# A change to a kernel

A Trainium2 kernel in raw Bass. Each change is traced through the code before it is run; then its result is given, and at the end why.

## The inputs

From the reference program:

~~~python
D_MODEL = 1024
BATCH = 1
SEQ = 256
DEPTH = 1
CHUNK = 64
N_MEM = 256
EPS = 1e-6
SB_HEADS = 8
SB_HEAD_DIM = 64
SB_WIDTH = SB_HEADS * SB_HEAD_DIM
SB_Q_BLOCK = 128
GDN_HEADS = 4
GDN_HEAD_DIM = 128
GDN_WIDTH = GDN_HEADS * GDN_HEAD_DIM
CONV_WIDTH = 4
X_HEADS = 4
X_HEAD_DIM = D_MODEL // X_HEADS
PEER_HEADS = 8
PEER_KEYS = 128
PEER_EXPERTS = PEER_KEYS * PEER_KEYS
PEER_TOPK = 16
PEER_QDIM = 256
PEER_TOKEN_BLOCK = 128
IN_SPLIT_SIZES = (SB_WIDTH, SB_WIDTH, SB_WIDTH, GDN_WIDTH, GDN_WIDTH, GDN_WIDTH, GDN_WIDTH,
                  GDN_HEADS, GDN_HEADS, D_MODEL, D_MODEL)
IN_COLS = 3 * SB_WIDTH + 4 * GDN_WIDTH + 2 * GDN_HEADS + 2 * D_MODEL
GLA_HEADS = 4
GLA_DK = 128
GLA_DV = 128
GLA_LOWRANK = 16
GLA_TAU = 16.0
GLA_QK = GLA_HEADS * GLA_DK
GLA_V = GLA_HEADS * GLA_DV
SGU_GROUPS = 4
SGU_GROUP_DIM = 128
SGU_BLOCK = 128
SGU_W = SGU_GROUPS * SGU_GROUP_DIM
PEER_DKEY = 256
PEER_NKEYS = 128
PEER_EXPERTS_2 = PEER_NKEYS * PEER_NKEYS
def setup_inputs(seed=0):
    out = dict(first_inputs(seed))
    for name, value in second_inputs(seed + 1).items():
        if name != "x":
            out[name + "_2"] = value
    return out
def setup_inputs(seed=0):
    import zlib
    import numpy as np
    out = dict(_drawn_inputs(seed))
    spreads = {}
    factors = {'g_cross': 3.327,
     'g_mem': 2.79,
     'gla_norm_g_2': 67.424,
     'sgu_ln_g_2': 154.462,
     'sgu_ln_b_2': 156.218,
     'sgu_b_2': 74.261,
     'g_peer': 3.065,
     'norm2_g_2': 21.175}
    for name, (base, spread) in spreads.items():
        noise = np.random.default_rng([zlib.crc32(name.encode()), seed]).standard_normal(out[name].shape)
        drawn = base * np.exp(spread * noise) if base else spread * noise
        out[name] = __import__('jax').numpy.asarray(drawn.astype(out[name].dtype))
    for name, factor in factors.items():
        out[name] = (out[name] * factor).astype(out[name].dtype)
    return out
~~~

## The kernel

This version passes the check below. Parts that the changes do not touch are left out, as marked.

~~~python
import numpy as np
import concourse.bass as bass
from concourse import mybir
from contextlib import ExitStack
F32 = mybir.dt.float32
F32R = mybir.dt.float32r
U32 = mybir.dt.uint32
ALU = mybir.AluOpType
ACT = mybir.ActivationFunctionType
AX = mybir.AxisListType
D = 1024
WR = 4
UR = 8
FD = 640
RAW_COLS = 512
# ... lines 16 to 21 stand in the diff
NEG = -1e30
(C_ID, C_L, C_UI, C_US, C_NLI, C_N1, C_NEG, C_M1, C_M1T, C_LC, C_SG, C_IOTA, C_END) = (
# ... lines 24 to 56 left out
        self.handle, self.by, self.count, self.values = handle, by, 0, {}
    def up(self, *step):
        self.count += self.by
        self.values[step] = self.count
        return self.handle, self.by
    def at(self, *step):
        return self.handle, self.values.get(step, 1) if Signal.counting else self.values[step]
    def now(self):
        return self.handle, self.count
class Ring:
# ... lines 67 to 78 left out
    def index(self, use):
        return (self.turn.get(use, 0) if Signal.counting else self.turn[use]) % len(self.places)
# ... lines 81 to 96 left out
    def wait_ge(self, *a):
        return self
    def then_inc(self, *a):
        return self
    def matmul(self, *a, **k):
        return self
# ... lines 103 to 114 left out
T_GATHER = {1: (351, 1.75), 2: (1268, 2.0)}
# ... lines 116 to 122 stand in the diff
LATER = 91
def dense_beat(l, c):
    return T_DENSE[l][0] + T_DENSE[l][1] * c
def dense_act(l, n):
    return dense_beat(l, 4 * n + 3) + 1
def gate_out(l, t, j):
    return T_GATE[l, t][0] + T_GATE[l, t][1] * (j + 1) + 1.4
# ... lines 130 to 146 left out
    return FIRST_SCORE[j] if (l, t) == (1, 0) else sel_beat(l, t, j) + (-4 if j else 5)
# ... lines 148 to 153 stand in the diff
        sb = lambda name, shape, dt=F32: ctx.enter_context(nc.sbuf_tensor(name, shape, dt))
# ... lines 155 to 159 left out
        VH, VL = sb("v_hi", [128, 2, D - RAW_COLS], F32R), sb("v_lo", [128, 2, D - RAW_COLS], F32R)
        SPARE = sb("spare_sb", [128, 4 * RAW_COLS])
        AB0 = sb("ab_sb", [128, 1024])
        BIG = sb("big_sb", [128, 32768])
        WSH, WSL = sb("wsm_hi", [128, 128], F32R), sb("wsm_lo", [128, 128], F32R)
        CST = sb("cst_sb", [128, C_END * 128])
        VEC = sb("vec_sb", [128, V_END])
        X = sb("x_sb", [128, 2, D])
        NT = sb("nt_sb", [128, 4096])
# ... lines 169 to 173 left out
        ROW = sb("row_sb", [128, D])
        SUB = sb("sub_sb", [128, 2, 256])
        SM = sb("sm_sb", [128, 420])
        with ExitStack() as early:
            GL = early.enter_context(nc.sbuf_tensor("g_lo", [128, 2, 256], F32R))
# ... lines 179 to 182 left out
        H = sb("h_sb", [128, 128])
        with ExitStack() as early:
            GH = early.enter_context(nc.sbuf_tensor("g_hi", [128, 2, 256], F32R))
        EF = sb("ef_sb", [128, 2, 2, 128])
        NP = ctx.enter_context(nc.psum_tensor("bank_n", [128, 1024], F32))
        banks = [NP[:, 0:512], NP[:, 512:1024]] + [ctx.enter_context(nc.psum_tensor(f"bank{i}", [128, 512], F32)) for i in range(2, 8)]
# ... lines 189 to 239 left out
        GM = BIG[:, :].rearrange("p (b c t) -> p b c t", b=2, c=128)
        UB = [BIG[:, i * D:(i + 1) * D] for i in range(UR)]
# ... lines 242 to 248 left out
        TN = [tb3, ta3]
# ... lines 250 to 257 stand in the diff
        LSL = [NT[:, 0:FD], CST[:, C_US * 128:C_US * 128 + FD], CST[:, C_US * 128 + FD:C_US * 128 + 2 * FD]] + [
            SPARE[:, i * FD:(i + 1) * FD] for i in range(3)]
        sums = [[banks[0], banks[1]], [banks[4], banks[5]]]
        total = [sums[0][0][:, 0:D - FD], [sums[1][0][:, :], sums[1][1][:, :]]]
# ... lines 262 to 276 left out
        x_in, mem_in, w_in, kq_in, mq_in, tq_in, sub_in, u_in, ut_in, v_in, low_in, out_in = slots = [
            [landing(f"{n}{i}") for i in range(k)] for n, k in (
                ("x_in", 2), ("mem_in", 2), ("w_in", WR), ("kq_in", 4), ("mq_in", 4), ("tq_in", 4), ("sub_in", 6), ("u_in", UR), ("ut_in", DR), ("v_in", 6), ("low_in", 6), ("out", 2))]
        ring_a, ring_b, ring_c, ring_m = Ring(banks[2:4]), Ring(banks[4:6]), Ring(banks[6:8]), Ring(banks[0:2])
# ... lines 281 to 307 left out
        pooled = lambda k: k % POOLDOT == 1
        def sync_program(e):
# ... lines 310 to 334 left out
            def weights():
# ... lines 336 to 338 left out
                def up(t, half_, beats):
                    for n in range(2):
                        yield beats[n]
                        chunk(("up", 1, t, half_, n), UP[1, half_] + n, (mix_p, "up", 1, t, half_, n))
# ... lines 343 to 387 left out
                    yield from query(1, h, b)
# ... lines 389 to 395 stand in the diff
                    chunk(("in2", n), 58 + n, (split_v, "lo", ("in2", n)))
                def up(t, h, n):
                    chunk(("up", 2, t, h, n), UP[2, h] + n, (mix_p, "up", 2, t, h, n))
# ... lines 399 to 414 left out
                e.wait_ge(*proj_p.at("mm", ("in2", 15)))
# ... lines 416 to 432 left out
            def rows():
                yield 119.5
# ... lines 435 to 444 stand in the diff
                e.dma_start(WLR, a["wlr"]).then_inc(*wlr_in.up("all"))
                e.dma_start(SGB, a["sgub"]).then_inc(*sgub_in.up("all"))
                yield 1077
                e.wait_ge(*sel_p.at("s", 1, 1, 3))
                e.dma_start(SUB[:, 0, :], a["subk2"]).then_inc(*subk2_in.up("all"))
                yield 1136
# ... lines 451 to 457 stand in the diff
                    n = subkey_place(t, h)
# ... lines 459 to 465 left out
                e.wait_ge(*proj_p.at("mm", ("mv", 3)))
                for h in range(2, 6):
                    load(0, h)
                for t, h, b in ((0, 6, FIRST_SEL[0] + 12), (1, 4, T_SEL[1, 1][0] + 10)):
                    yield b
                    e.wait_ge(*sel_p.at("s", 1, t, 0))
                    load(t, h)
                    load(t, h + 1)
            def dense(l):
                for c in range(128):
                    yield dense_beat(l, c - DR) + 0.2 if c >= DR else (352, 1250)[l - 1]
                    if c == 0:
                        e.wait_ge(*proj_p.at("mm", ("mv", 3) if l == 1 else ("in2", 15)))
                    if c >= DR:
                        e.wait_ge(*dense_p.at("c", l, c - DR))
# ... lines 481 to 490 stand in the diff
                        if s - 6 < 128 - TAIL:
                            e.wait_ge(*val_v.at("vl", l, s - 6))
                        e.wait_ge(*val_p.at("whole", l, s - 6))
                    lo_ = FD if ts == (0,) else 0
# ... lines 495 to 501 stand in the diff
                                    X[:, t, h * 512:(h + 1) * 512]).then_inc(*out_in[t].up(h))
            in_turn(first(), weights(), weights2(), rows(), subkeys(), dense(1), values(1), dense(2), values(2), store())
            for t in range(2):
                e.wait_ge(*out_in[t].at(1))
        def tensor_program(e):
# ... lines 507 to 587 left out
            def gdn(t):
# ... lines 589 to 720 left out
            def row(what, l, ring, place, beat):
                yield beat
                for h in range(2):
                    bk = take(ring, ("row", what, l, h), (row_a, what, l, h))
                    if h == 0:
                        e.wait_ge(*row_in.at(what, l))
                    e.matmul(bk[:, :], cm(C_UI)[0:1, :], place[0:1, h * 512:(h + 1) * 512], start=True, stop=True).then_inc(*row_p.up(what, l, h))
# ... lines 728 to 805 left out
            def mixer1(t):
                if t == 0:
                    yield from up(1, 0, 0, OSB[0], (169.4, 172.8), [stick_a.at("out", 0, 1)])
                    yield from up(1, 0, 1, OG[0], (176.2, 179.6), [gdn_v.at(0, "og")])
                    yield from square(("sq", 1), 0, 213, mix_v.at("mg", 1, 0, 1))
                else:
                    yield from up(1, 1, 0, OSB[1], (288, 291.4), [stick_a.at("out", 1, 1)])
                    yield from up(1, 1, 1, OG[1], (295, 298.4), [gdn_v.at(1, "og")])
                    yield from square(("sq", 1), 1, 302, mix_v.at("mg", 1, 1, 1))
                yield from cross(t)
# ... lines 816 to 820 left out
            def peer_norm(l, t):
                b = {(1, 0): 294, (1, 1): 292 + LATER, (2, 0): 1234, (2, 1): 1280}[l, t]
                yield from transposed(ring_a, ("peer", l), t, N[:, t, :], (b, b + 0.8), "n3", norm_a)
            def queries(l, t):
# ... lines 825 to 838 left out
            def scores(l, t):
# ... lines 840 to 852 left out
            def experts(l, t):
                yield T_GATE[l, 1][0] - 5 if t else T_GATE[l, t][0] - 6
                bk = take(ring_c, ("et", l, t), (gate_v, "eq", l, 1, 31) if t else (gate_a, "et", l, 0))
                e.wait_ge(*sel_v.at("er", l, t, 3))
                for w in range(2):
                    i = e.transpose(hs(bk, w), EF[:, t, w, :], ident)
                i.then_inc(*gate_p.up("et", l, t))
            def dense(l):
                for c in range(128):
                    yield dense_beat(l, c)
                    if c % 4 == 0:
                        bk = take(ring_b, ("h", l, c // 4), (dense_a, "h", l, c // 4))
                        if c == 0:
                            e.wait_ge(*norm_a.at("tab", "peer", l, 1, 1))
                    e.wait_ge(*ut_in[c % DR].at(l, c))
                    for k in range(8):
                        i = e.matmul(hs(bk, c % 4), UT[:, c % DR, k * 128:(k + 1) * 128], TN[1][:, k, :], start=k == 0, stop=k == 7)
                    i.then_inc(*dense_p.up("c", l, c))
            def gates(l, t):
# ... lines 872 to 877 left out
                else:
                    e.wait_ge(*dot_v.at("mu", l, 7))
                e.transpose(bk[:, 0:128], GATE[:, 1, :] if t else H[:, :], ident).then_inc(*gate_p.up("at", l, t))
                for j in range(32):
                    yield T + dt * j + 2
                    place = ab[j % len(ab)]
                    bk = take(ring_a, ("gm", l, t, j), (gate_v if t and groups_before(l, j) else gate_a, "gm", l, t, j))
                    e.wait_ge(*gate_a.at("sc", l, t, j))
                    for n in range(4):
# ... lines 887 to 895 stand in the diff
                        for x in range(2):
                            take(ring_b, ("sums", l, x), (fin_v, "fin", l, 1, 1))
                    yield T_VAL[l][0] + T_VAL[l][1] * s - 0.5
                    e.wait_ge(*v_in[vslot(s)].at(l, s))
                    if s == 0:
                        e.wait_ge(*gate_a.at("gm", l, 1, 31))
# ... lines 902 to 913 stand in the diff
                        if part == 0:
                            e.wait_ge(*val_a.at("gh", l, s))
                        else:
                            e.wait_ge(*val_v.at(("", "gl", "vl")[part], l, s))
                        for w, t in enumerate(ts):
                            i = e.matmul(total[1][1] if t else total[0], x[:, w, :], y[:, b, (0 if t else FD - RAW_COLS):],
                                         start=part == 0 and s == 0, stop=False)
                        if part:
                            i.then_inc(*val_p.up(f"p{part}", l, s))
# ... lines 923 to 1001 left out
            def sgu(t):
                yield (1129, 1196)[t]
                bk = take(ring_c, ("sgu", t), (sgu_v, t, "yb"))
# ... lines 1005 to 1008 left out
                for g in range(4):
                    e.matmul(hs(bk, g), hs(XC, g), hs(SWT, g), start=True, stop=False)
# ... lines 1011 to 1018 stand in the diff
                    row("final", 2, ring_c, ROW, T_VAL[2][0] + 20))
        def scalar_program(e):
# ... lines 1021 to 1024 left out
            def squares(step, src, beats, ready):
                for h in range(2):
                    yield beats[h]
                    for r in ready[h]:
                        e.wait_ge(*r)
                    if h == 0 and norm_a.count:
                        e.wait_ge(*norm_a.now())
                    act(half(JUNK, h), half(src, h), ACT.Square, accum_out=small(1, "sq", *step, h)).then_inc(*norm_a.up("sq", *step, h))
# ... lines 1033 to 1044 left out
            def norm_mem():
                for t in range(2):
                    yield from squares(("mem", t), MN[:, t, :], (22 + t, 22.3 + t), [[mem_in[t].at("mem")], []])
            def split_one(use, beat):
                yield beat
                (wh, wl), free = (ring_s2 if second(use) else ring_s).take(use, (proj_p, "mm", use))
                for f in free:
                    e.wait_ge(*f)
# ... lines 1053 to 1061 stand in the diff
                e.wait_ge(*wsm_in.at("all"))
                copy(WSH[:, 0:64], WSM).then_inc(*split_a.up("wsm", 1))
# ... lines 1064 to 1147 left out
            def gdn(t):
# ... lines 1149 to 1250 left out
            def row(what, l, place, beat):
                yield beat
                for h in range(2):
                    e.wait_ge(*row_p.at(what, l, h))
                    copy(half(place, h), ring_c.place(("row", what, l, h))[:, :]).then_inc(*row_a.up(what, l, h))
            def mixer1(t):
# ... lines 1257 to 1286 left out
            def peer_norm(l, t):
# ... lines 1288 to 1300 left out
            def queries(l, t):
                for j in range(4):
                    yield turned_beat(l, t, j)
                    e.wait_ge(*sel_p.at("q", l, t, 2 * j + 1))
                    if j or t:
                        e.wait_ge(*sel_p.at("s", l, *((t, j - 1) if j else (0, 3))))
                    elif l == 2:
                        e.wait_ge(*sgu_p.at(1))
                    copy(SW[:, 0:512], ring_c.place(("q", l, t, j))[:, :]).then_inc(*sel_a.up("qt", l, t, j))
            def softmax(l, t):
                for j in range(4):
                    yield sel_beat(l, t, j) + 23
                    F = SV[:, j % 2, :]
                    e.wait_ge(*sel_v.at("nb", l, t, j))
                    for h in range(2):
                        act(GATE[:, t, j * 32 + h * 16:j * 32 + (h + 1) * 16], F[:, 192 + 16 * h:208 + 16 * h], ACT.Exp,
                            bias=F[:, 224 + h:225 + h], accum_out=F[:, 226 + h:227 + h]).then_inc(*sel_a.up("ge", l, t, j, h))
            def experts(l):
# ... lines 1319 to 1330 left out
            def dense(l):
# ... lines 1332 to 1349 left out
            def gates(l, t):
# ... lines 1351 to 1358 left out
                copy(GATE[:, t, :], ring_c.place(("at", l, t))[:, 0:128]).then_inc(*gate_a.up("at", l, t))
                e.wait_ge(*gate_a.now())
                def place_out(j):
                    done = groups_before(l, j) if t else 0
                    part = lying(l, done)[1]
                    if j == 0:
                        e.wait_ge(*sel_p.at("q", l, 1, 7))
                    if done < 32:
                        e.wait_ge(*gate_p.at("mm", l, t, j))
                        copy(GM[:, t, part, 4 * j:4 * j + 4], by_chunk(ring_a.place(("gm", l, t, j))[:, :])[:, part, :]).then_inc(*gate_a.up("gm", l, t, j))
                for j in range(32):
                    yield T + dt * j + 1
                    place = ab[j % len(ab)]
                    e.wait_ge(*gate_v.at("eq", l, t, j))
                    for n in range(4):
                        i = copy(hs(place, n), hs(place, n), GATE[:, t, 4 * j + n:4 * j + n + 1])
                    i.then_inc(*gate_a.up("sc", l, t, j))
                    if j:
                        yield gate_out(l, t, j - 1)
                        place_out(j - 1)
# ... lines 1379 to 1385 stand in the diff
                    if s > 1:
                        e.wait_ge(*val_p.at("p1", l, s - 2))
                        e.wait_ge(*val_v.at("vl", l, s - 2))
                    elif s == 0:
                        e.wait_ge(*dense_p.at("c", l, 127))
                    copy(VH[:, b, :], VSL[vslot(s)][:, RAW_COLS:D]).then_inc(*val_a.up("vh", l, s))
# ... lines 1392 to 1406 stand in the diff
                    yield from squares(("n2", t), X[:, t, :], (b, b + 0.6), [[norm_v.at("fin", 1, t, h)] for h in range(2)])
                    yield from hi(norm_a, ("n2",), T2[t], t, (1049.5 + 34 * t, 1050 + 34 * t), [norm_v.at("tab", "n2", t, h) for h in range(2)])
            def keys():
                for t in range(2):
                    for n in range(4):
                        yield ((1055, 1058.5, 1076.5, 1080), (1087.5, 1091, 1094.3, 1097.7))[t][n]
                        dst = (K2 if n < 2 else V2)[t][:, n % 2 * 256:n % 2 * 256 + 256]
                        bk = (ring_a if n < 2 else ring_b).place(("kv", n))
                        e.wait_ge(*kv_p.at("kv", n, t))
                        copy(dst, bk[:, t * 256:(t + 1) * 256]).then_inc(*kv_a.up(n, t))
# ... lines 1417 to 1437 left out
            def gla(t):
# ... lines 1439 to 1462 left out
                if t == 0:
                    yield at(1121)
                    e.wait_ge(*gla_p.at(t, "kv", 0))
                    copy(ST2, ring_c.place(("gla", t, "kv", 0))[:, :]).then_inc(*gla_a.up(t, "st", 0))
# ... lines 1467 to 1474 left out
            def sgu(t):
                yield (1122.5, 1189.5)[t]
                e.wait_ge(*sgu_v.at(t, "xc"))
# ... lines 1478 to 1484 stand in the diff
                    final(2, 0), final(2, 1))
        def vector_program(e):
            def tt(out, x, y, op):
                return e.tensor_tensor(out, x, y, op)
            def ts(out, x, s1, op0, s2=None, op1=None):
                return e.tensor_scalar(out, x, s1, s2, op0, op1) if op1 is not None else e.tensor_scalar(out, x, s1, None, op0)
            def stt(out, x, s, y, op0, op1):
                return e.scalar_tensor_tensor(out, x, s, y, op0, op1)
            def mean(step, beats):
# ... lines 1494 to 1496 left out
                ts(s0, s0, D * EPS, ALU.add).then_inc(*norm_v.up("s0", *step))
# ... lines 1498 to 1500 left out
                ts(m, s1, s0, ALU.add, 1.0 / D, ALU.mult).then_inc(*norm_v.up("ms", *step))
# ... lines 1502 to 1594 left out
            def gdn(t):
# ... lines 1596 to 1733 left out
            def mixer1(t):
# ... lines 1735 to 1742 left out
                for n in range(2):
# ... lines 1744 to 1754 left out
                    for h in (2 * n, 2 * n + 1):
                        ts(PP[t][:, h, :], PP[t][:, h, :], rc[:, h:h + 1], ALU.mult).then_inc(*cross_v.up("pn", t, h))
# ... lines 1757 to 1762 left out
            def weighted(what, l, t, dst, beats):
                for h in range(2):
                    yield beats[h]
                    if h == 0:
                        e.wait_ge(*norm_g.at(what, l, t))
                        e.wait_ge(*row_a.at("peer" if what == "peer" else "final", l, 1))
                    stt(half(dst, h), half(X[:, t, :], h), small(1, "r", what, l, t), half(ROW, h), ALU.mult, ALU.mult).then_inc(
                        *norm_v.up("n3" if what == "peer" else "fin", *(("peer",) if what == "peer" else ()), l, t, h))
            def peer_norm(l, t):
                b = {(1, 0): 288.6, (1, 1): 288.6 + LATER, (2, 0): 1232, (2, 1): 1278}[l, t]
# ... lines 1773 to 1779 stand in the diff
                S2 = SW[:, 512:1024]
# ... lines 1781 to 1783 left out
                for j in range(4):
# ... lines 1785 to 1794 left out
                    for v in range(4):
                        yield beat(v)
                        if v == 0:
                            e.wait_ge(*sel_p.at("s", l, t, j))
# ... lines 1799 to 1875 left out
            def experts(l):
                T, dt = T_DOT[l]
                for k in range(128):
                    g = UB[k % UR]
                    yield T + dt * k
                    if not pooled(k):
                        if k == 0:
                            e.wait_ge(*norm_a.at("np", l, 1))
                        e.wait_ge(*u_in[k % UR].at(l, k))
                        e.tensor_tensor_reduce(g, g, NP[:, :], 1.0, 0.0, ALU.mult, ALU.add, H[:, k:k + 1]).then_inc(*dot_v.up("dot", l, k))
            def weights(l):
                T, dt = T_DOT[l]
                for k in range(15, 128, 16):
                    yield T + dt * min(k + 9, 131)
                    hb = H[:, k - 15:k + 1]
                    e.wait_ge(*dot_a.at("act", l, k // 16))
                    e.wait_ge(*sel_v.at("gf", l, 0, k // 32))
                    tt(hb, hb, GATE[:, 0, k - 15:k + 1], ALU.mult).then_inc(*dot_v.up("mu", l, k // 16))
            def gates(l, t):
# ... lines 1895 to 1906 left out
                for j in range(32):
# ... lines 1908 to 1913 left out
                    elif j == 0:
                        e.wait_ge(*(gate_p.at("mm", l, 1, 31) if t == 0 else proj_p.at("mm", ("mv", 3) if l == 1 else ("in2", 15))))
                    tt(place.rearrange("p (w j c) -> p w j c", w=2, j=4), io.unsqueeze(1).unsqueeze(1).broadcast_to([128, 2, 4, 128]),
                       which[:, :, 4 * j:4 * j + 4].unsqueeze(3).broadcast_to([128, 2, 4, 128]), ALU.is_equal).then_inc(*gate_v.up("eq", l, t, j))
# ... lines 1918 to 1924 left out
            def dense(l):
                for n in range(32):
                    done, p = gates_before(l, n), dense_place(l, n)
                    yield dense_act(l, n) + (6 if l == 1 else 2.5)
                    if done:
                        e.wait_ge(*gate_a.at("gm", l, 1, done - 1))
                        e.wait_ge(*dense_a.at("h", l, n))
                        x = GM[:, 1, 4 * p:4 * p + 4, 0:4 * done]
                        tt(x, x, HB[n % 4][:, :, 0:4 * done], ALU.mult).then_inc(*dense_v.up("w", l, n))
# ... lines 1934 to 1946 stand in the diff
                    gh, gl = [x[:, b, 0:n * 128].rearrange("p (a t) -> p a t", a=n) for x in (GH, GL)]
                    e.wait_ge(*val_a.at("gh", l, s))
                    tt(gl, gs, f32(gh), ALU.subtract).then_inc(*val_v.up("gl", l, s))
# ... lines 1950 to 1960 stand in the diff
                yield 965
                e.wait_ge(*val_v.now())
# ... lines 1963 to 1965 left out
                tt(r4(SWT), r4(SWT), cm4(C_SG), ALU.mult).then_inc(*sgu_v.up("mask"))
# ... lines 1967 to 1972 stand in the diff
            def gla(t):
# ... lines 1974 to 1979 left out
                stt(s1, s1, 0.0, s0, ALU.min, ALU.subtract).then_inc(*gla_v.up(t, "la"))
# ... lines 1981 to 2018 left out
            def sgu(t):
# ... lines 2020 to 2029 left out
                ts(sm, sm, -1.0 / 512, ALU.mult).then_inc(*sgu_v.up(t, "mean"))
                e.wait_ge(*sgu_v.now())
                ts(XC, SV2[t], sm, ALU.add).then_inc(*sgu_v.up(t, "xc"))
                yield b + 5
                e.wait_ge(*sgu_a.at(t))
                ts(m, ss, 1.0 / 512, ALU.mult, EPS, ALU.add).then_inc(*sgu_v.up(t, "m"))
# ... lines 2036 to 2039 left out
                stt(XC, XC, r, LNR[:, 0:512], ALU.mult, ALU.mult).then_inc(*sgu_v.up(t, "xr"))
                e.wait_ge(*sgu_v.now())
                tt(XC, XC, LNR[:, 512:1024], ALU.add).then_inc(*sgu_v.up(t, "vn"))
# ... lines 2043 to 2046 left out
                else:
# ... lines 2048 to 2054 stand in the diff
        def gpsimd_program(e):
            def root(out, x, n):
                return e.tensor_tensor(out, x, vec(V_MHALF) if n == 1 else vec(V_MHALF).broadcast_to([128, n]), ALU.pow)
            def rstd(step, beat):
                yield beat
                e.wait_ge(*norm_v.at("ms", *step))
                root(small(1, "r", *step), small(1, "ms", *step), 1).then_inc(*norm_g.up(*step))
            def norms():
                yield 5.5
                e.wait_ge(*vec_in.at("all"))
                yield from rstd(("x", 0), 6)
                yield from rstd(("x", 1), 7)
                yield from rstd(("mem", 0), 24)
                yield from rstd(("mem", 1), 31)
                yield from rstd(("cross", 0), 229)
                yield from rstd(("peer", 1, 0), 290.5)
                yield from rstd(("cross", 1), 229 + LATER)
                yield from rstd(("peer", 1, 1), 290.5 + LATER)
                yield from rstd(("fin", 1, 0), 1042.5)
                yield from rstd(("n2", 0), 1046)
                yield from rstd(("fin", 1, 1), 1077.5)
# ... lines 2076 to 2083 stand in the diff
                root(small(8, "r8", t), small(8, "ss", t), 8).then_inc(*gdn_g.up(t, "r8"))
                yield gdn_beat(t, 152.4)
                e.wait_ge(*gdn_v.at(t, "f2"))
                root(small(4, "fac", t), small(4, "fac", t), 4).then_inc(*gdn_g.up(t, "fac"))
            def gather(out, table, k):
                return e.indirect_dma_start(out, None, table, bass.IndirectOffsetOnAxis(ap=IDX[:, k:k + 1], axis=0))
            def rows(l):
                T, dt = T_GATHER[l]
                for k in range(128):
# ... lines 2093 to 2095 left out
                    if k == 0:
                        e.wait_ge(*proj_p.at("mm", ("mv", 3) if l == 1 else ("in2", 15)))
                    if l == 2 and k in (0, 2):
                        e.wait_ge(*mix_p.at("sq", 2, 1, k // 2))
                    if k >= UR:
                        e.wait_ge(*(dot_a if pooled(k - UR) else dot_v).at("dot", l, k - UR))
                    gather(UB[k % UR], a[f"u{l}"], k).then_inc(*u_in[k % UR].up(l, k))
            def dots(l):
                T, dt = T_GATHER[l]
                for k in range(1, 128, POOLDOT):
                    yield T + dt * (k + 6) + 0.9
                    if k == 1:
# ... lines 2108 to 2114 stand in the diff
                        e.wait_ge(*dot_v.at("mu", l, 7))
                    if n >= LOWS + 6:
                        e.wait_ge(*low_v.at(l, n - 6))
                    elif n == LOWS + 3:
                        e.wait_ge(*dense_p.at("c", l, 127))
                    elif 3 <= n < LOWS + 3:
                        e.wait_ge(*low_v.at(l, n - 3))
                    gather(LSL[low_slot(n)], a[f"vl{l}"], n).then_inc(*low_in[low_slot(n)].up(l, n))
# ... lines 2123 to 2157 left out
def lay_out(i):
# ... lines 2159 to 2176 left out
    chunked = lambda u: u.reshape(128, 128, 8, 128).transpose(1, 3, 2, 0).reshape(128, 128, 1024)
# ... lines 2178 to 2197 left out
    out = {
# ... lines 2199 to 2201 left out
        "subk1": f("peer_subkeys")[0].transpose(0, 3, 1, 2).reshape(8, 128, 256),
# ... lines 2203 to 2209 stand in the diff
def kernel(**inputs):
# ... lines 2211 to 2215 left out
    aps["out"] = nc.dram_tensor("out_0_dram", (256, D), F32, kind="ExternalOutput").ap()
# ... lines 2217 to 2219 left out
~~~

## The check

Each version is built for the chip and then run in the instruction-level simulator with its race detector on. The run must end, and the outputs must be finite and agree with the reference within bounds. A version can fail by a data race, a semaphore race, a deadlock, NaN or inf, wrong values, a read of memory that it has not written, or a refusal by the build. The simulator fills memory that was never written with NaN and refuses most reads of bytes that still belong to an earlier tile. The race detector takes semaphore waits and drains, with what follows from them, as order. Queue order serves between TensorE's matmuls and transposes, except in the row-tile case below; on another engine it does not order a compute instruction's write after an earlier compute instruction's read, whatever the distance. It also counts as data races, when nothing orders them, two engines on one PSUM bank and 32-partition quadrant, reads included; two matmuls from different row tiles of one tiling mode into one bank and quadrant; and two Pool instructions in which different Q7 cores both read or both write the same 16 partitions, the cores being counted from each operand's start partition. A wait on an engine's compute instruction covers its earlier compute instructions. Most reads of SBUF or PSUM bytes last written under another tensor's name are refused, padding included.

## Change 1, to the kernel above

~~~diff
--- before.py
+++ after.py
@@ -16,6 +16,7 @@
 DR = 4
 TAIL = 8
 POOLDOT = 3
+FULL = (1,)
 P_NORM2, P_STICK1, P_GDN1 = -1, 6, 4
 P_TILE1 = ((0, 0), (1, 0))
 EPS = 1e-6
@@ -116,7 +117,9 @@
 T_DOT = {1: (359, 1.75), 2: (1282, 2.0)}
 T_DENSE = {1: (396, 2.05), 2: (1290, 2.4)}
 T_GATE = {(1, 0): (598, 1.7), (1, 1): (510, 1.7), (2, 0): (1545, 1.7), (2, 1): (1470.3, 1.7)}
-T_VAL = {1: (768, 2.1), 2: (1713, 2.4)}
+T_VAL = {1: (768, 2.1, 2.85), 2: (1713, 2.4, 3.2)}
+T_ROW = {1: (590, 4.6), 2: (1536, 4.6)}
+EARLY = 38
 T_LOW = {1: (600, 2.3), 2: (1547, 2.3)}
 LOWS = 24
 LOW_PACE = 1.15
@@ -148,6 +151,8 @@
 def low_slot(n):
     return n % 3 if n < LOWS else (n - LOWS) % 6
 def low_beat(l, n):
+    if l in FULL:
+        return T_ROW[l][0] + T_ROW[l][1] * n if n < EARLY else T_VAL[l][0] + T_VAL[l][2] * (n - EARLY)
     return T_LOW[l][0] + T_LOW[l][1] * n if n < LOWS else T_VAL[l][0] + T_VAL[l][1] * LOW_PACE * (n - LOWS)
 def build(nc, a):
     with ExitStack() as ctx:
@@ -250,8 +255,11 @@
         XS2, T2 = [B2(5120, 1024), B2(2048, 1024)], [k8(B2(3072, 1024)), k8(B2(4096, 1024))]
         GLU = {1: ACT.Gelu, 2: ACT.Gelu_apprx_tanh}
         CORD = list(range(64, 128)) + list(range(64))
-        STEPS = [(c, (0, 1)) for c in CORD[:-TAIL]] + [(c, (t,)) for t in range(2) for c in CORD[-TAIL:]]
-        LAST = (127, 127 + TAIL)
+        BOTH = [(c, (0, 1)) for c in CORD[:-TAIL]] + [(c, (t,)) for t in range(2) for c in CORD[-TAIL:]]
+        steps = lambda l: [(c, (1,)) for c in CORD] if l in FULL else BOTH
+        last = lambda l, t: 127 + TAIL * (t == 1 and l not in FULL)
+        gated = lambda l: (1,) if l in FULL else (0, 1)
+        step_of = lambda l, c: CORD.index(c)
         VSL = [SW[:, 0:D], SW[:, D:2 * D]] + [NT[:, o:o + D] for o in (3072, 1024, 2048)] + [AB0[:, :]]
         vslot = lambda s: s % 6
         HB = [NT[:, o:o + 512].rearrange("p (c t) -> p c t", c=4) for o in (1024, 1536, 3072, 3584)]
@@ -389,7 +397,10 @@
             def weights2():
                 for n in range(4):
                     yield 860 + 32 * n
-                    e.wait_ge(*val_v.at("gl", 1, STEPS.index((79 + 16 * n, (0, 1)))))
+                    if 1 in FULL:
+                        e.wait_ge(*sel_p.at("q", 1, 1, 7))
+                    else:
+                        e.wait_ge(*val_v.at("gl", 1, step_of(1, 79 + 16 * n)))
                     chunk(("kv", n), 54 + n, (kv_p, "kv", n, 1))
                 for n in range(16):
                     yield 1085 + 3.4 * n if n < 4 else (1097, 1102, 1113, 1119, 1126, 1133, 1139, 1146, 1154, 1159, 1165, 1171)[n - 4]
@@ -435,10 +446,10 @@
                 e.wait_ge(*stick_a.at("out", 0, 1))
                 e.dma_start(ROW[0:1, :], a["rows"][R_PEER:R_PEER + 1, :]).then_inc(*row_in.up("peer", 1))
                 yield T_VAL[1][0] + 10
-                e.wait_ge(*gate_p.at("mm", 1, 0, 31))
+                e.wait_ge(*gate_p.at("mm", 1, gated(1)[0], 31))
                 e.dma_start(ROW[0:1, :], a["rows"][R_FINAL:R_FINAL + 1, :]).then_inc(*row_in.up("final", 1))
                 yield 960
-                e.wait_ge(*val_p.at("p1", 1, STEPS.index((127, (0, 1)))))
+                e.wait_ge(*val_p.at("p1", 1, step_of(1, 127)))
                 e.dma_start(LNR[0:1, :], a["rows"][R_LN:R_LN + 1, :]).then_inc(*row_in.up("ln", 1))
                 e.dma_start(SWT, a["sguw"]).then_inc(*sguw_in.up("all"))
                 e.dma_start(GUP, a["gup"]).then_inc(*gup_in.up("all"))
@@ -451,7 +462,7 @@
                 e.wait_ge(*norm_v.at("fin", 1, 1, 1))
                 e.dma_start(ROW[0:1, :], a["rows"][R_NORM2:R_NORM2 + 1, :]).then_inc(*row_in.up("peer", 2))
                 yield T_VAL[2][0] + 10
-                e.wait_ge(*gate_p.at("mm", 2, 0, 31))
+                e.wait_ge(*gate_p.at("mm", 2, gated(2)[0], 31))
                 e.dma_start(ROW[0:1, :], a["rows"][R_FINAL2:R_FINAL2 + 1, :]).then_inc(*row_in.up("final", 2))
             def subkeys():
                 def load(t, h):
@@ -481,10 +492,10 @@
                     e.dma_start(UT[:, c % DR, :], a[f"ut{l}"][4 * dense_place(l, c // 4) + c % 4]).then_inc(*ut_in[c % DR].up(l, c))
             def values(l):
                 table = a[f"v{l}"]
-                for s, (c, ts) in enumerate(STEPS):
-                    yield max(dense_beat(l, 125), gate_out(l, 0, 30)) + s if s < 6 else T_VAL[l][0] + T_VAL[l][1] * (s - 5)
+                for s, (c, ts) in enumerate(steps(l)):
+                    yield max(dense_beat(l, 125), gate_out(l, gated(l)[0], 30)) + s if s < 6 else T_VAL[l][0] + T_VAL[l][1] * (s - 5)
                     if s < 2 or s == 5:
-                        e.wait_ge(*gate_p.at("mm", l, 0, 31))
+                        e.wait_ge(*gate_p.at("mm", l, gated(l)[0], 31))
                     elif s < 5:
                         e.wait_ge(*(dense_v.at("w", l, 31) if s < 4 else dense_p.at("c", l, 127)))
                     else:
@@ -495,7 +506,7 @@
                     e.dma_start(VSL[vslot(s)][:, lo_:D], table[c, :, lo_:D]).then_inc(*v_in[vslot(s)].up(l, s))
             def store():
                 for t in range(2):
-                    yield T_VAL[2][0] + T_VAL[2][1] * LAST[t] + 10
+                    yield T_VAL[2][0] + T_VAL[2][1] * last(2, t) + 10
                     for h in range(2):
                         e.wait_ge(*norm_v.at("fin", 2, t, h))
                         e.dma_start(a["out"][t * 128:(t + 1) * 128, h * 512:(h + 1) * 512],
@@ -887,9 +898,10 @@
                         i = e.matmul(hs(bk, n), hs(place, n), hs(place, 4 + n), start=True, stop=True)
                     i.then_inc(*gate_p.up("mm", l, t, j))
             def values(l):
-                for s, (c, ts) in enumerate(STEPS):
+                for s, (c, ts) in enumerate(steps(l)):
                     b = s % 2
                     n = len(ts)
+                    whole = s >= 128 - TAIL
                     gh, gl = [x[:, b, 0:n * 128].rearrange("p (a t) -> p a t", a=n) for x in (GH, GL)]
                     if s == 0:
                         yield T_VAL[l][0]
@@ -902,12 +914,12 @@
                         e.wait_ge(*gate_v.at("gm", l, 1, 31))
                         e.wait_ge(*dense_v.at("w", l, 31))
                     if 1 in ts:
-                        i = e.matmul(total[1][0], GM[:, 1, c, :], VSL[vslot(s)][:, 0:RAW_COLS], start=s == 0, stop=s == LAST[1])
-                    if n == 1:
+                        i = e.matmul(total[1][0], GM[:, 1, c, :], VSL[vslot(s)][:, 0:RAW_COLS], start=s == 0, stop=s == last(l, 1))
+                    if whole:
                         i = e.matmul(total[1][1] if 1 in ts else total[0], GM[:, ts[0], c, :], VSL[vslot(s)][:, (RAW_COLS if 1 in ts else FD):D],
-                                     start=False, stop=s == LAST[ts[0]])
+                                     start=False, stop=s == last(l, ts[0]))
                     i.then_inc(*val_p.up("whole", l, s))
-                    if n == 1:
+                    if whole:
                         continue
                     for part, (x, y) in enumerate(((gh, VH), (gl, VH), (gh, VL))):
                         yield T_VAL[l][0] + T_VAL[l][1] * s + 0.6 * part
@@ -1011,8 +1023,8 @@
                     i = e.matmul(hs(bk, g), cm(C_UI)[0:1, :], hs(SGB, g), start=False, stop=True)
                 i.then_inc(*sgu_p.up(t))
             in_turn(norm_x(), norm_mem(), proj(), gdn(0), stick(0), row("peer", 1, ring_c, ROW, 124), mixer1(0), memory(), stick(1),
-                    peer_norm(1, 0), gdn(1), queries(1, 0), scores(1, 0), mixer1(1), experts(1, 0), peer_norm(1, 1), queries(1, 1), scores(1, 1),
-                    dense(1), experts(1, 1), gates(1, 1), gates(1, 0), values(1), row("final", 1, ring_c, ROW, T_VAL[1][0] + 20),
+                    peer_norm(1, 0), gdn(1), queries(1, 0), scores(1, 0), mixer1(1), peer_norm(1, 1), queries(1, 1), scores(1, 1),
+                    dense(1), experts(1, 1), gates(1, 1), values(1), row("final", 1, ring_c, ROW, T_VAL[1][0] + 20),
                     row("ln", 1, ring_c, LNR, 970), norm_2(), keys(), proj2(), gla(0), sgu(0), gla(1), sgu(1),
                     row("peer", 2, ring_c, ROW, 1161), mixer2(0), mixer2(1), peer_norm(2, 0), queries(2, 0), scores(2, 0), experts(2, 0),
                     peer_norm(2, 1), queries(2, 1), scores(2, 1), dense(2), experts(2, 1), gates(2, 1), gates(2, 0), values(2),
@@ -1053,9 +1065,9 @@
                 w, landed = weight(use)
                 e.wait_ge(*landed)
                 if use == ("in2", 0):
-                    e.wait_ge(*val_v.at("gl", 1, STEPS.index((55, (0, 1)))))
+                    e.wait_ge(*(low_v.at(1, 127) if 1 in FULL else val_v.at("gl", 1, step_of(1, 55))))
                 elif use == ("in2", 1):
-                    e.wait_ge(*val_p.at("whole", 1, LAST[1]))
+                    e.wait_ge(*val_p.at("whole", 1, last(1, 1)))
                 copy(wh, w).then_inc(*split_a.up("hi", use))
             def splits():
                 yield 7.5
@@ -1379,7 +1391,7 @@
                 yield gate_out(l, t, 31)
                 place_out(31)
             def values(l):
-                for s, (c, ts) in enumerate(STEPS[:128 - TAIL]):
+                for s, (c, ts) in enumerate(steps(l)[:128 - TAIL]):
                     b, n = s % 2, len(ts)
                     yield T_VAL[l][0] + T_VAL[l][1] * s - (5 if s < 3 else 2)
                     e.wait_ge(*v_in[vslot(s)].at(l, s))
@@ -1392,15 +1404,18 @@
                     yield T_VAL[l][0] + T_VAL[l][1] * s - (1 if s else 0.5)
                     if s == 0:
                         e.wait_ge(*dense_v.at("w", l, 31))
-                        e.wait_ge(*gate_a.at("gm", l, 0, 31))
-                        e.wait_ge(*gate_v.at("eq", l, 0, 31))
+                        e.wait_ge(*(gate_v.at("gm", l, 1, 31) if l in FULL else gate_a.at("gm", l, 0, 31)))
+                        e.wait_ge(*(gate_p.at("et", l, 1) if l in FULL else gate_v.at("eq", l, 0, 31)))
                     if s > 1:
                         e.wait_ge(*val_p.at("p2", l, s - 2))
                     gs = GM[:, ts[0]:ts[-1] + 1, c, :]
                     copy(GH[:, b, 0:n * 128].rearrange("p (a t) -> p a t", a=n), gs).then_inc(*val_a.up("gh", l, s))
             def final(l, t):
-                b = T_VAL[l][0] + T_VAL[l][1] * LAST[t] + 4.5
-                yield from squares(("fin", l, t), X[:, t, :], (b, b + 0.4), [[fin_v.at("fin", l, 1, 0) if t else low_v.at(l, 127)], [fin_v.at("fin", l, t, t)]])
+                b = T_VAL[l][0] + T_VAL[l][1] * last(l, t) + 4.5
+                if t == 0 and l in FULL:
+                    b = low_beat(l, 127) + 8
+                yield from squares(("fin", l, t), X[:, t, :], (b, b + 0.4), [[fin_v.at("fin", l, 1, 0) if t else low_v.at(l, 127)],
+                                                                             [fin_v.at("fin", l, 1, 1) if t else low_v.at(l, 127) if l in FULL else fin_v.at("fin", l, 0, 0)]])
             def norm_2():
                 for t in range(2):
                     b = 1043.5 + 34 * t
@@ -1478,7 +1493,7 @@
                 act(SW[:, 512:1024], SW[:, 0:512], ACT.Square, accum_out=small(1, "sss", t)).then_inc(*sgu_a.up(t))
             in_turn(norm_x(), splits(), norm_mem(), proj(), silus(), betas(), gdn(0), stick(0), row("peer", 1, ROW, 126), mixer1(0), memory_hi(),
                     memory(), stick(1), gdn(1), peer_norm(1, 0), mixer1(1), queries(1, 0), softmax(1, 0), experts(1), peer_norm(1, 1),
-                    queries(1, 1), softmax(1, 1), dense(1), gates(1, 1), gates(1, 0), values(1), row("final", 1, ROW, T_VAL[1][0] + 21),
+                    queries(1, 1), softmax(1, 1), dense(1), gates(1, 1), values(1), row("final", 1, ROW, T_VAL[1][0] + 21),
                     row("ln", 1, LNR, 971), final(1, 0), final(1, 1), norm_2(), keys(), proj2(), gla(0), sgu(0), gla(1), sgu(1),
                     row("peer", 2, ROW, 1162), peer_norm(2, 0), queries(2, 0), softmax(2, 0), experts(2), peer_norm(2, 1),
                     queries(2, 1), softmax(2, 1), dense(2), gates(2, 1), gates(2, 0), values(2), row("final", 2, ROW, T_VAL[2][0] + 21),
@@ -1773,7 +1788,9 @@
                 yield from mean(("peer", l, t), (b, b + 0.8))
                 yield from weighted("peer", l, t, N[:, t, :], (b + 2.4, b + 3))
             def final(l, t):
-                b = T_VAL[l][0] + T_VAL[l][1] * LAST[t] + 5
+                b = T_VAL[l][0] + T_VAL[l][1] * last(l, t) + 5
+                if t == 0 and l in FULL:
+                    b = low_beat(l, 127) + 8.5
                 yield from mean(("fin", l, t), (b, b + 0.8))
                 yield from weighted("fin", l, t, X[:, t, :], (b + 2.4, b + 3))
             def select(l, t):
@@ -1934,13 +1951,18 @@
             def lows(l):
                 for n in range(128):
                     yield low_beat(l, n) + 6
-                    dst = X[:, 0, 0:FD]
+                    dst = X[:, 0, :] if l in FULL else X[:, 0, 0:FD]
                     if n:
                         e.wait_ge(*low_v.at(l, n - 1))
-                    e.wait_ge(*low_in[low_slot(n)].at(l, n))
-                    stt(dst, LSL[low_slot(n)], H[:, n:n + 1], dst, ALU.mult, ALU.add).then_inc(*low_v.up(l, n))
+                    if l in FULL:
+                        if n % 16 == 0:
+                            e.wait_ge(*dot_v.at("mu", l, n // 16))
+                        e.wait_ge(*u_in[n % UR].at(l, 128 + n))
+                    else:
+                        e.wait_ge(*low_in[low_slot(n)].at(l, n))
+                    stt(dst, UB[n % UR] if l in FULL else LSL[low_slot(n)], H[:, n:n + 1], dst, ALU.mult, ALU.add).then_inc(*low_v.up(l, n))
             def values(l):
-                for s, (c, ts_) in enumerate(STEPS[:128 - TAIL]):
+                for s, (c, ts_) in enumerate(steps(l)[:128 - TAIL]):
                     b, n = s % 2, len(ts_)
                     yield T_VAL[l][0] + T_VAL[l][1] * s - 0.4
                     gs = GM[:, ts_[0]:ts_[-1] + 1, c, :]
@@ -1950,11 +1972,13 @@
                     yield T_VAL[l][0] + T_VAL[l][1] * s
                     tt(VL[:, b, :], VSL[vslot(s)][:, RAW_COLS:D], f32(VH[:, b, :]), ALU.subtract).then_inc(*val_v.up("vl", l, s))
             def sums_out(l, t):
+                if t == 0 and l in FULL:
+                    return
                 for m, (n0, n1) in enumerate(((0, RAW_COLS), (RAW_COLS, D)) if t else ((FD, D),)):
-                    yield T_VAL[l][0] + T_VAL[l][1] * LAST[t] + 3.2 + 0.5 * m
+                    yield T_VAL[l][0] + T_VAL[l][1] * last(l, t) + 3.2 + 0.5 * m
                     if t == 0:
                         e.wait_ge(*low_v.now())
-                    e.wait_ge(*val_p.at("whole", l, LAST[t]))
+                    e.wait_ge(*val_p.at("whole", l, last(l, t)))
                     xs = X[:, t, n0:n1]
                     tt(xs, xs, total[1][m] if t else total[0], ALU.add).then_inc(*fin_v.up("fin", l, t, m))
             def norm_2():
@@ -1967,6 +1991,8 @@
                 for t in range(2):
                     b = 1044.5 + 34 * t
                     yield from mean(("n2", t), (b, b + 0.8))
+                    if t == 0 and 1 in FULL:
+                        e.wait_ge(*val_p.at("whole", 1, last(1, 1)))
                     yield from scaled(("n2", t), XS2[t], X[:, t, :], (b + 2, b + 2.4))
                     yield from gained(("n2", t), T2[t], ring_c, V_N1, (b + 3.6, b + 4.4))
                     yield from lo(norm_v, norm_a, ("n2",), T2[t], t, (b + 5.7, b + 6.3))
@@ -2048,7 +2074,7 @@
                     e.wait_ge(*gla_v.at(1, "kd"))
                 tt(Y2[t][:, 512:1024], ring_c.place(("sgu", t))[:, :], SUT[t], ALU.mult).then_inc(*sgu_v.up(t, "yb"))
             in_turn(norm_x(0), norm_x(1), splits(), norm_mem(), conv(), betas(), gdn(0), stick(0), mixer1(0), memory_lo(), stick(1), gdn(1), peer_norm(1, 0),
-                    experts(1), weights(1), select(1, 0), mixer1(1), peer_norm(1, 1), select(1, 1), gates(1, 1), dense(1), gates(1, 0), lows(1),
+                    experts(1), weights(1), select(1, 0), mixer1(1), peer_norm(1, 1), select(1, 1), gates(1, 1), dense(1), lows(1),
                     values(1), sums_out(1, 0), sums_out(1, 1), final(1, 0), final(1, 1), norm_2(), gla(0), sgu(0), gla(1), sgu(1),
                     mixer2(0), mixer2(1), peer_norm(2, 0), experts(2), weights(2), select(2, 0), peer_norm(2, 1), select(2, 1), gates(2, 1), dense(2), gates(2, 0),
                     lows(2), values(2), sums_out(2, 0), sums_out(2, 1), final(2, 0), final(2, 1))
@@ -2076,8 +2102,8 @@
                 yield from rstd(("n2", 1), 1080)
                 yield from rstd(("peer", 2, 0), 1233.5)
                 yield from rstd(("peer", 2, 1), 1279.5)
-                yield from rstd(("fin", 2, 0), T_VAL[2][0] + T_VAL[2][1] * LAST[0] + 6)
-                yield from rstd(("fin", 2, 1), T_VAL[2][0] + T_VAL[2][1] * LAST[1] + 6)
+                yield from rstd(("fin", 2, 0), T_VAL[2][0] + T_VAL[2][1] * last(2, 0) + 6)
+                yield from rstd(("fin", 2, 1), T_VAL[2][0] + T_VAL[2][1] * last(2, 1) + 6)
             def gdn(t):
                 yield gdn_beat(t, 67.2)
                 e.wait_ge(*gdn_v.at(t, "a1"))
@@ -2108,7 +2134,18 @@
                         e.wait_ge(*norm_v.at("n3", "peer", l, 0, 1))
                     e.wait_ge(*u_in[k % UR].at(l, k))
                     e.tensor_tensor(UB[k % UR], UB[k % UR], N[:, 0, :], ALU.mult).then_inc(*dot_g.up("dot", l, k))
+            def value_rows(l):
+                for n in range(128):
+                    yield low_beat(l, n)
+                    if n < UR:
+                        e.wait_ge(*(dot_a if pooled(128 + n - UR) else dot_v).at("dot", l, 128 + n - UR))
+                    else:
+                        e.wait_ge(*low_v.at(l, n - UR))
+                    gather(UB[n % UR], a[f"vl{l}"], n).then_inc(*u_in[n % UR].up(l, 128 + n))
             def lows(l):
+                if l in FULL:
+                    yield from value_rows(l)
+                    return
                 for n in range(128):
                     yield low_beat(l, n)
                     if n == 0:
@@ -2203,7 +2240,7 @@
         "subk2": np.concatenate([f("peer_k1_2")[0].T, f("peer_k2_2")[0].T], axis=1),
         "sguw": f("sgu_w_2")[0].transpose(2, 0, 1).reshape(128, 512),
         "sgub": f("sgu_b_2")[0].reshape(1, 512),
-        "u1": f("peer_u")[0], "ut1": chunked(f("peer_u")[0]), "vl1": f("peer_v")[0][:, :FD], "v1": f("peer_v")[0].reshape(128, 128, D).transpose(1, 0, 2),
+        "u1": f("peer_u")[0], "ut1": chunked(f("peer_u")[0]), "vl1": f("peer_v")[0], "v1": f("peer_v")[0].reshape(128, 128, D).transpose(1, 0, 2),
         "u2": f("peer_u_2")[0], "ut2": chunked(f("peer_u_2")[0]), "vl2": f("peer_v_2")[0][:, :FD], "v2": f("peer_v_2")[0].reshape(128, 128, D).transpose(1, 0, 2),
     }
     return {k: np.ascontiguousarray(v) for k, v in out.items()}
~~~

### Trace

1. The hunks in order.
- `FULL = (1,)`, three-field `T_VAL`, `T_ROW`, `EARLY` and a `low_beat` branch: beats only.
- `steps`, `last`, `gated`, `step_of` replace `STEPS` and `LAST`. Layer 1 gets 128 steps, all `(1,)`; `last(1, t)` is 127.
- Sync: `weights2` waits on `sel_p` q 1 1 7; ROW and value loads wait on `mm` of token block 1.
- Tensor: `whole` replaces `n == 1`; `experts(1, 0)` and `gates(1, 0)` leave.
- Scalar: the `in2` split waits, `values` at s = 0 and `final` change; `gates(1, 0)` leaves.
- Vector: `lows` reads `UB` over all 1024 columns of `X[:, 0, :]`; `sums_out(1, 0)` is empty; `norm_2` gains a wait; `gates(1, 0)` leaves.
- Pool: `value_rows` gathers `vl1` rows into `UB` on `u_in`; the layer 2 `rstd` beats use `last`.
- Layout: `vl1` is full width.

2. Does the gather ring hold? Gather n = 0 goes to `UB[0]` and waits on the dot of k = 120, also slot 0, through `dot_v`. n = 1 waits on k = 121, pooled, through `dot_a`. From n = 8, `low_v.at(l, n - UR)` frees the slot; n = 127 waits on low 119, slot 7. The reader waits on `u_in[n % UR].at(l, 128 + n)`, a distinct key. The full wait lands before the next gather to that slot is allowed, so no two DMAs share an in-flight count. This ring closes.

3. Is `UB` free of GM? `UB` covers BIG columns 0..8191, inside `GM[:, 0]`. Layer 1 steps touch only `GM[:, 1]`, columns 16384 and up. The kv chunks previously waited for a vector read at steps 15, 31, 47 and 63. The exact placement is left out; the printed waits fit the upper part of half 0.

4. Is H ready? `lows` waits on `mu` at every multiple of 16: group 0 at n = 0, group 7 at n = 112. H columns are therefore scaled before use. `X[:, 0, :]` was last used by the first peer norm, near beat 294. The wait on `mu` 0 (beat 401) covers the earlier vector instructions and, through `dot_a` act, the scalar ones.

5. GH is opened and released just before EF, so the two can share bytes. The scalar engine writes GH at s = 0 after `gate_p.at("et", l, 1)`, which covers the last EF transposes. `dense_v.at("w", l, 31)` (beat about 663) follows `mu` 7 (beat 588), so the vector engine's own GATE reads precede `gl` as well.

6. Sums: layer 1 matmuls use `total[1]`, banks 4 and 5. Both start at s = 0. With `w = 0`, `t = 1`, the left operand is `GH[:, b, 0:128]`, the block just written. Steps 120 to 127 take the `whole` path, with stop at 127. Bank 0 is no longer used by this phase. The counts agree.

7. Value slots on sync: slots 0, 1 and 5 wait on `mm` 1 1 31. That chains through `sc` and `eq` to the vector engine's select, so the SW and AB0 readers have finished. Slots 2 to 4 keep their dense waits.

8. Removed producers include the `gate_p`/`gate_a`/`gate_v` keys of (1, 0). Printed waits for them are replaced. The scalar copy of ("et", l, 0) stands in left-out lines, so whether it goes away with `gates(1, 0)` cannot be read here.

9. Do the moved end phases keep a consistent order over engines? `final(1, 0)` on the vector engine: low_beat(1, 127) = 768 + 2.85·89 = 1021.65, plus 8.5 gives b = 1030.15. Its `weighted` stands at 1032.55 and waits on `norm_g` for fin 1 0. Pool places that `rstd` at 1042.5, after the gathers, the last at 1021.65. The needed scalar squares stand at 1029.65 and wait on low 127 (vector, 1027.65). No cycle here.

10. `sums_out(1, 1)`: 768 + 2.1·127 + 3.2 = 1037.9 and 1038.4, dependent on tensor step 127. That wait can be met.

11. `final(1, 1)` on the vector engine: before the change, b = 768 + 2.1·135 + 5 = 1056.5 and `weighted` stood at 1058.9. Now `last(1, 1)` is 127, so b = 1039.7 and `weighted("fin", 1, 1, ...)` stands at 1042.1 and 1042.7. `norm_2` still has `b = 1044.5 + 34 * t`, so `mean(("n2", 0))` begins at 1044.5. Before, the mean of n2 0 preceded the weighted fin 1 1; now it follows it.

12. What does that weighted wait on? `e.wait_ge(*norm_g.at(what, l, t))`, raised only by Pool's `rstd(("fin", 1, 1), 1077.5)`. Pool's `norms()` is one generator and reads `rstd(("fin", 1, 0), 1042.5)`, `rstd(("n2", 0), 1046)`, `rstd(("fin", 1, 1), 1077.5)`. These lines did not move. The n2 0 entry first executes `e.wait_ge(*norm_v.at("ms", *step))`, which the vector engine raises only in `mean(("n2", 0))`.

13. So the vector engine stands at weighted fin 1 1, waiting for Pool's fin 1 1 root. Pool stands at n2 0, waiting for a vector instruction queued behind that wait. Could `in_turn` order otherwise? Its body is left out, but the values, lows and gates generators interleave only by their yielded beats, and `norms()` cannot reorder its own yields. `norm_g` is also a single count, so fin 1 1 has a higher value than n2 0. The cycle holds on every schedule.

14. The added `norm_2` wait on `val_p` whole 127 comes later than the blocked instruction; tensor reaches step 127 by itself.

15. Ranking: the gather ring, GM halves, GH/EF reuse and sums close on printed lines. The unseen "et" copy remains a small build risk. The certain fault is the vector and Pool cycle at fin 1 1 against n2 0, because the vector beats moved with `last` while the Pool beats 1046 and 1077.5 stayed. The forecast is a deadlock at the end of layer 1.

Verdict before the run: it deadlocks (chance of passing: 4 in 100).

### Result

The version deadlocked.

~~~text
DeadlockException: Deadlock detected!
simulate(): machine quiescent with 26 timeline(s) still parked — deadlock:
  core 0 I-16838: parked on SemWait { wait: SyncWait { sync_type: semaphore, id: 101, ant_name: Some("norm_v"), wait_mode: sem_ge_imm, wait_value: Some(59), wait_reg: None }, receive_overhead_ns: 29 }
  core 0 I-2740: parked on SemWait { wait: SyncWait { sync_type: semaphore, id: 101, ant_name: Some("norm_v"), wait_mode: sem_ge_imm, wait_value: Some(58), wait_reg: None }, receive_overhead_ns: 35 }
[cut]
~~~

## Trying a fix

Steps 11 to 13 found it. The message, cut after two of 26 waits, names `norm_v` at 59 and 58; likely they are the n2 0 scaling and `ms` counts, queued behind weighted fin 1 1. Pool must raise fin 1 1 before n2 0, matching the new vector order.

~~~diff
--- before.py
+++ after.py
@@ -2098,6 +2098,6 @@
                 yield from rstd(("peer", 1, 1), 290.5 + LATER)
                 yield from rstd(("fin", 1, 0), 1042.5)
+                yield from rstd(("fin", 1, 1), 1043)
                 yield from rstd(("n2", 0), 1046)
-                yield from rstd(("fin", 1, 1), 1077.5)
                 yield from rstd(("n2", 1), 1080)
                 yield from rstd(("peer", 2, 0), 1233.5)
~~~

Scalar squares, vector means and Pool roots now all run fin 1 0, fin 1 1, n2 0, n2 1. Fin 1 1 needs only the sums and its own squares, so Pool reaches n2 0 after the vector engine has passed the weighted rows. `norm_g` is recounted by `up`, so its waits follow. The risk is a second fault hidden until now, such as a race over reused `BIG` bytes or an unseen reader of the removed ("et", 1, 0) work. Chance of passing: 62 in 100.

The patched version passed the check.

The run confirms that moving fin 1 1 ahead of n2 0 in Pool's `norms()` removes the deadlock, and that no second fault lay behind it for the check; it was not run on a chip. One clause of the try is too strong: Pool may reach its n2 0 wait before the vector engine has run the weighted fin 1 1 rows. What matters is that Pool has by then raised the root that those rows wait on. The patch cures the fault: it only reorders two roots and gives up no part of the change. The reading of counts 59 and 58 as n2 0 steps rests on left-out lines and stays unproven.

## Why change 1 failed

The rule comes from the code: of two in-order streams that wait on each other, neither may wait for a raise that the other has queued behind a wait for something later in the first stream. Before the change the vector engine's weighted fin 1 1 stood at 1058.9, after the n2 0 mean at 1044.5, which agreed with Pool's list. The Trainium skill's page on debugging hangs names unsatisfiable semaphore waits as a cause, so a chip would hang too (not run).

The trace in hindsight. The forecast was right. Steps 11 to 13 decided it, and they hold. Step 1's "beats only" is wrong for `FULL`, which also selects the steps, several waits and the rows that `lows` reads.

Step 3's "the printed waits fit the upper part of half 0" and step 8's doubt about the scalar "et" copy rest on left-out lines, as does step 13's reading of `in_turn`. The run reached simulation, so the build risk of step 8 is settled, and the deadlock fits step 13. The patched version keeps the UB ring, the GH and EF reuse and the kv placement, so those doubts close for the check.

To carry over. When a constant that sets the beats on one engine changes, recompute the merged order there and compare it with every in-order partner that it exchanges waits with, above all one whose beats are fixed literals. Here that meant the vector engine's weighted and mean steps against the list in Pool's `norms()`.
